# A change to a kernel

A Trainium2 kernel in Tile for eight cores. Each change is traced through the code before it is run; then its result is given, and at the end why.

## The inputs

From the reference program:

~~~python
D_MODEL = 2048
BATCH = 1
SEQ = 256
DEPTH = 2
GRID_W = 64
CTX_LEN = 256
N_MIXERS = 2
EPS = 1e-6
RWKV_HEAD = 64
RWKV_HEADS = D_MODEL // RWKV_HEAD
RWKV_LORA = max(32, int(round(1.8 * D_MODEL ** 0.5 / 32)) * 32)
RWKV_GN_EPS = 64e-5
N_SHIFT_TARGETS = 6
RET_HEADS = 8
RET_QK_HEAD = D_MODEL // RET_HEADS
RET_V_DIM = 2 * D_MODEL
RET_V_HEAD = RET_V_DIM // RET_HEADS
RET_IN_DIM = 2 * D_MODEL + 2 * RET_V_DIM
RET_CHUNK = 64
ROPE_BASE = 10000.0
N_RWKV_LAYERS = (DEPTH + N_MIXERS - 1) // N_MIXERS
N_RET_LAYERS = DEPTH // N_MIXERS
kernel_name = "hybrid_rwkv7_retention_dit_trunk"
F32 = jnp.float32
_first_inputs = setup_float32
~~~

The reference program's inputs, by name, type and shape, before any split over the cores:

~~~text
x: bfloat16 [1, 256, 2048]
c: bfloat16 [1, 2048]
ctx: bfloat16 [1, 256, 2048]
c_ctx: bfloat16 [2048]
ada_w: bfloat16 [2, 2048, 6144]
ada_b: bfloat16 [2, 6144]
norm_g: bfloat16 [2, 2048]
rk_mix: bfloat16 [1, 6, 2048]
rk_w_in: bfloat16 [1, 4, 2048, 2048]
rk_w0: bfloat16 [1, 2, 2048]
rk_w1: bfloat16 [1, 2, 2048, 96]
rk_w2: bfloat16 [1, 2, 96, 2048]
rk_a0: bfloat16 [1, 2, 2048]
rk_a1: bfloat16 [1, 2, 2048, 96]
rk_a2: bfloat16 [1, 2, 96, 2048]
rk_k_k: bfloat16 [1, 2048]
rk_k_a: bfloat16 [1, 2048]
rk_r_k: bfloat16 [1, 32, 64]
rk_ln_g: bfloat16 [1, 2048]
rk_ln_b: bfloat16 [1, 2048]
rk_w_out: bfloat16 [1, 2048, 2048]
rt_w_in: bfloat16 [1, 2048, 12288]
rt_decay_logit: bfloat16 [1, 2, 8]
rt_gn_g: bfloat16 [1, 4096]
rt_w_out: bfloat16 [1, 4096, 2048]
final_g: bfloat16 [2048]
~~~

## The kernel

This version passes the check below. Parts that the changes do not touch are left out, as marked.

~~~python
import math
import numpy as np
from concourse import mybir
import concourse.bass as bass
BF = mybir.dt.bfloat16
F16 = mybir.dt.float16
F32 = mybir.dt.float32
AF = mybir.ActivationFunctionType
OP = mybir.AluOpType
AX = mybir.AxisListType
P = 128
C8 = ("core_a", "core_b", "hbm")
GRP = [list(range(8))]
def input_shard_spec():
    return {
        "rk_w_in": (None, None, None, C8),
        "rk_w0": (None, None, C8),
        "rk_w2": (None, None, None, C8),
        "rk_a0": (None, None, C8),
        "rk_a2": (None, None, None, C8),
        "rk_k_k": (None, C8),
        "rk_k_a": (None, C8),
# ... lines 23 to 33 left out
    same = (s // 64) == (t // 64)
# ... lines 35 to 58 left out
def kernel(tc, ins, outs):
    nc = tc.nc
    V, S, PL, T = nc.vector, nc.scalar, nc.gpsimd, nc.tensor
    out = outs[0]
    early, late = _consts()
    CW = early.shape[1]
# ... lines 65 to 68 left out
    def evac(o, i):
        flip[0] ^= 1
        if flip[0]:
            V.tensor_copy(o, i)
        else:
            S.copy(o, i)
    def bcl(ap, n):
        return ap.unsqueeze(len(ap.shape)).to_broadcast(list(ap.shape) + [n])
    sb = tc.alloc_tile_pool(name="sb", bufs=1)
    pp = tc.alloc_tile_pool(name="pp", bufs=1, space=bass.MemoryType.PSUM)
    dp = sb
    def psA():
        return pp.tile([P, 512], F32, tag="pa", bufs=3, name="psa")
    def psB():
        return pp.tile([P, 512], F32, tag="pb", bufs=5, name="psb")
    def psBh(dt):
        return pp.tile([P, 1024], dt, tag="pb", bufs=5, name="psbh")
    def psX():
        return psB()
    def w4(shape, dt=BF):
        return sb.tile(shape, dt, tag="w4", bufs=8, name="w4")
    def q4(shape, dt):
        return sb.tile(shape, dt, tag="q4", bufs=6, name="q4")
    def mm_(*a, **k):
        return tc.keep_in_program_order(T.matmul(*a, **k))
    def tp_(*a, **k):
        return tc.keep_in_program_order(T.transpose(*a, **k))
    def pl_tt(*a, **k):
        return tc.keep_in_program_order(PL.tensor_tensor(*a, **k))
    def pl_ts(*a, **k):
        return tc.keep_in_program_order(PL.tensor_scalar(*a, **k))
    idb = sb.tile([P, P], BF, name="idb")
    PL.memset(idb[:], 1.0)
    PL.affine_select(out=idb[:], in_=idb[:], pattern=[[1, P]], compare_op=OP.is_equal, fill=0.0, base=0, channel_multiplier=-1)
    idh = sb.tile([P, P], F16, name="idh")
    V.tensor_copy(idh[:], idb[:])
    ones = sb.tile([P, P], BF, name="ones")
    PL.memset(ones[:], 1.0)
    xt = []
    def load_x(i):
        t = w4([P, 2048])
        src = ins["ctx"][0] if i < 2 else ins["x"][0]
        nc.sync.dma_start(out=t[:], in_=src[(i % 2) * P : (i % 2 + 1) * P, :])
        xt.append(t)
    load_x(0)
    load_x(1)
    rowsA = sb.tile([P, P], BF, tag="rowsA", bufs=1, name="rowsA")
    rowsB = sb.tile([P, P], BF, name="rowsB")
# ... lines 117 to 127 left out
    lgr = sb.tile([P, 2], BF, name="lgr")
    with nc.allow_non_contiguous_dma(reason="two decay logits"):
        nc.scalar.dma_start(out=lgr[:], in_=ins["rt_decay_logit"].rearrange("a b c -> a (b c)").to_broadcast([P, 2]))
    def load_ada(l, th):
        ws = []
        for h in range(2):
            w = w4([P, 8, 256])
            nc.sync.dma_start(
                out=w[:], in_=ins["ada_w"][l].rearrange("(k p) n -> p k n", p=P)[:, 8 * h : 8 * h + 8, bass.ds(pid * 256 + th * 2048, 256)]
            )
            ws.append(w)
        return ws
# ... lines 140 to 144 left out
    cst = sb.tile([P, CW], F16, name="cst")
    nc.sync.dma_start(out=cst[:], in_=cdram[:, :])
    win = {}
    def load_win(j):
        win[j] = []
        for h in range(2):
            w = w4([P, 8, 256])
            nc.sync.dma_start(out=w[:], in_=ins["rk_w_in"][0, j].rearrange("(k p) n -> p k n", p=P)[:, 8 * h : 8 * h + 8, :])
            win[j].append(w)
# ... lines 154 to 160 left out
    bc = sb.tile([P, 5, 256], BF, name="bc")
    w2t = sb.tile([97, 4, 256], BF, tag="w2t", bufs=1, name="w2t")
# ... lines 163 to 176 left out
    def take(n):
        a = cst[:, o[0] : o[0] + n]
        o[0] += n
        return a
    LE, LT, GT, GE = take(P), take(P), take(P), take(P)
    CIND = take(2)
    MASKF, MASKR = take(P), take(P)
    LVL = [take(64) for _ in range(6)]
    I64 = take(64)
    CNT = take(6)
    eps = {}
    for v_ in (1e-6, 64e-5, 0.0):
        t_ = sb.tile([P, 1], F32, name=f"eps{len(eps)}")
        PL.memset(t_[:], v_)
        eps[v_] = t_
    def prsqrt(o_, t, mul, add):
        n_ = t.shape[0]
        S.activation(o_, t, AF.Sqrt, scale=mul, bias=eps[add][0:n_])
        V.reciprocal(o_, o_)
    colA = sb.tile([P, P], F32, name="colA")
    colB = sb.tile([P, P], F32, name="colB")
    for rows, col in ((rowsA, colA), (rowsB, colB)):
        ps = psBh(BF)
        tp_(ps[:, 0:P], rows[:], idb[:])
        V.tensor_copy(col[:], ps[:, 0:P])
    silc = sb.tile([P, 16, 2], F16, name="silc")
    S.activation(silc[:].rearrange("p k v -> p v k"), colA[:, 0:32].rearrange("p (v k) -> p v k", v=2), AF.Silu)
    lx = sb.tile([P, 2], F32, name="lx")
    lgs = sb.tile([P, 2], F32, name="lgs")
    lneg = sb.tile([P, 2], F32, name="lneg")
    l256 = sb.tile([P, 2], F32, name="l256")
# ... lines 208 to 216 left out
    adao = sb.tile([P, 12, 2], F32, name="adao")
    ada0 = sb.tile([P, 8, 4, 2], F32, name="ada0")
    ada1 = sb.tile([P, 8, 8, 2], F32, name="ada1")
    def ada_mm(keys):
        for l, th in keys:
            w = adaw[l, th]
            ps = psB()
            for t2 in range(2):
                for kt in range(16):
                    mm_(ps[:, t2 * 2 : t2 * 2 + 2], lhsT=w[kt // 8][:, kt % 8, t2 * P : (t2 + 1) * P], rhs=silc[:, kt, :], start=(kt == 0), stop=(kt == 15))
            i0 = (l * 3 + th) * 2
            V.tensor_tensor(
                adao[:, i0 : i0 + 2, :], ps[:, 0:4].rearrange("p (t v) -> p t v", v=2), bcl(colB[:, 64 + i0 // 2 : 71 + i0 // 2 : 6], 2), op=OP.add
            )
    hT = sb.tile([P, 16, 512], F16, tag="hT", bufs=1, name="hT")
    ssq = sb.tile([P, 4], F32, name="ssq")
    dgs = sb.tile([P, 4, P], F16, tag="be", bufs=2, name="dgs")
    def xstat(n):
        jk = q4([P, 2048], F16)
        if n % 2 == 0:
            S.activation(jk[:], xt[n][:], AF.Square, accum_out=ssq[:, n : n + 1])
        else:
            V.scalar_tensor_tensor(jk[:], xt[n][:], 1.0, xt[n][:], op0=OP.mult, op1=OP.mult, accum_out=ssq[:, n : n + 1])
        prsqrt(ssq[:, n : n + 1], ssq[:, n : n + 1], 1.0 / 2048, 1e-6)
# ... lines 241 to 245 left out
    with tc.collective(replica_groups=GRP, shared_outs=[ada0[:]], sems=1) as cc:
        inc = cc.remote_dma_broadcast_einops(
            ada0[:].rearrange("p r a v -> p r (a v)"), adao[:, 0:4, :].rearrange("p a v -> p (a v)"), remote_sem=cc.sems[0], repeat="R p f -> S p R f"
        )
        cc.wait_inc(cc.sems[0], inc, acquire=[ada0[:]])
    xstat(2)
    xstat(3)
    for n in range(2, 4):
        V.tensor_scalar(dgs[:, n, :], idh[:], ssq[:, n : n + 1], None, op0=OP.mult)
    def mk_gs(nm, g_col, shift, scale):
        G = sb.tile([P, 16, 2], F32, name="Gm" + nm)
        Sh = sb.tile([P, 16, 2], F32, name="Sh" + nm)
        V.tensor_scalar(G[:].rearrange("p (r t) v -> p r t v", t=2), scale, 1.0, None, op0=OP.add)
        V.tensor_tensor(G[:], G[:], bcl(g_col, 2), op=OP.mult)
        V.tensor_copy(Sh[:].rearrange("p (r t) v -> p r t v", t=2), shift)
        return G, Sh
# ... lines 262 to 277 left out
    dxT = sb.tile([P, 16, 512], F16, tag="dxT", bufs=1, name="dxT")
    SUB = OP.subtract
    def neg(k0, k1, sl):
        V.tensor_scalar(dxT[:, k0:k1, sl], hT[:, k0:k1, sl], -1.0, None, op0=OP.mult)
    def diff(k0, k1, dst0, src0, ln):
        e = pl_tt if dst0 < 256 and k0 in (4, 8) else V.tensor_tensor
        e(dxT[:, k0:k1, dst0 : dst0 + ln], hT[:, k0:k1, src0 : src0 + ln], hT[:, k0:k1, dst0 : dst0 + ln], op=SUB)
# ... lines 285 to 300 left out
    def mixcol(j, kt):
        return colA[:, 32 + j * 16 + kt : 33 + j * 16 + kt]
    def project(j, done):
        def mix(b4):
            t = q4([P, 4, 512], F16)
            for i in range(4):
                kt = b4 * 4 + i
                if i == 0 or (i == 3 and b4 % 2):
                    V.tensor_scalar(t[:, i, :], dxT[:, kt, :], mixcol(j, kt), None, op0=OP.mult)
                elif i == 1:
                    S.activation(t[:, i, :], dxT[:, kt, :], AF.Copy, scale=mixcol(j, kt))
                else:
                    pl_ts(t[:, i, :], dxT[:, kt, :], mixcol(j, kt), 0.0, op0=OP.mult, op1=OP.add)
            V.tensor_tensor(t[:], t[:], hT[:, b4 * 4 : b4 * 4 + 4, :], op=OP.add)
            return t
        nxt = mix(0)
        yield
        pa = [psA(), psA()]
        for b4 in range(4):
            xm, nxt = nxt, (mix(b4 + 1) if b4 < 3 else None)
            for i in range(4):
                kt = b4 * 4 + i
                for n in range(4):
                    mm_(pa[n // 2][:, (n % 2) * 256 : (n % 2) * 256 + 256], lhsT=xm[:, i, n * P : (n + 1) * P], rhs=win[j][kt // 8][:, kt % 8, :], start=(kt == 0 and n % 2 == 0), stop=(kt == 15 and n % 2 == 1))
                if kt == 15:
                    done(pa)
                yield
    bg = [iter(())]
    flags = set()
    def fill(k):
        for _ in range(k):
            next(bg[0], 0)
    def need(f):
        while f not in flags:
            next(bg[0])
    def tok(dt, name, extra=(), **kw):
        return sb.tile([P, 4, *extra, 256], dt, name=name, **kw)
# ... lines 338 to 340 left out
    nrm = sb.tile([P, 16], F32, name="nrm")
    def done_k(pk):
        kkf = tok(F32, "kkf", tag="g4", bufs=2)
        sqs = sb.tile([P, 1024], F32, tag="g4", bufs=2, name="sqs")
        for h in range(2):
            pv = pk[h][:].rearrange("p (n c) -> p n c", n=2)
            S.copy(k_t[:, 2 * h : 2 * h + 2, :], pv)
            V.tensor_tensor(kkf[:, 2 * h : 2 * h + 2, :], pv, bc[:, 0:1, :].to_broadcast([P, 2, 256]), op=OP.mult)
        S.activation(sqs[:], kkf[:].rearrange("p n c -> p (n c)"), AF.Square)
        V.reduce_sum(nrm[:], sqs[:].rearrange("p (h c) -> p h c", c=64), axis=AX.X)
        V.tensor_scalar(nrm[:], nrm[:], 1e-24, None, op0=OP.max)
        prsqrt(nrm[:], nrm[:], 1.0, 0.0)
        V.tensor_tensor(kk[:].rearrange("p n (h c) -> p (n h) c", c=64), kkf[:].rearrange("p n (h c) -> p (n h) c", c=64), bcl(nrm[:], 64), op=OP.mult)
        pl_ts(nkk[:], kk[:], -0.5, 0.0, op0=OP.mult, op1=OP.add)
    r_t = tok(F16, "r_t", tag="r_t", bufs=1)
    def done_r(pr):
        for h in range(2):
            evac(r_t[:, 2 * h : 2 * h + 2, :], pr[h][:].rearrange("p (n c) -> p n c", n=2))
    v_t = None
    def done_v(pv_):
        for h in range(2):
            evac(v_t[:, 2 * h : 2 * h + 2, :], pv_[h][:].rearrange("p (n c) -> p n c", n=2))
    kds = tok(F16, "kds", tag="kds", bufs=1)
    ldum = sb.tile([P, 1], F32, name="ldum")
    def done_g(pg):
        for h in range(2):
            pvg = pg[h][:]
            sg = sb.tile([P, 512], F32, tag="ee", bufs=3, name="sg")
            S.activation(sg[:], pvg, AF.Silu)
            sgv = sg[:].rearrange("p (n c) -> p n c", n=2)
            ns = slice(2 * h, 2 * h + 2)
            pl_tt(lg_s[:, ns, :], sgv, bc[:, 3:4, :].to_broadcast([P, 2, 256]), op=OP.mult)
            rr = sb.tile([P, 2, 256], F32, tag="ee", bufs=3, name="rr")
            pl_tt(rr[:], kds[:, ns, :], r_t[:, ns, :], op=OP.mult)
            pl_tt(rr[:], rr[:], bc[:, 2:3, :].to_broadcast([P, 2, 256]), op=OP.mult)
            bsum = sb.tile([P, 8], F32, tag="bsum", bufs=2, name="bsum")
            V.reduce_sum(bsum[:], rr[:].rearrange("p n (h c) -> p (n h) c", c=64), axis=AX.X)
            V.tensor_tensor(
                rr[:].rearrange("p n (h c) -> p (n h) c", c=64), v_t[:, ns, :].rearrange("p n (h c) -> p (n h) c", c=64), bcl(bsum[:], 64), op=OP.mult
            )
            pl_tt(rr[:], rr[:], bc[:, 4:5, :].to_broadcast([P, 2, 256]), op=OP.add)
            pl_tt(ad_s[:, ns, :], rr[:], sgv, op=OP.mult)
        S.activation(ldum[:], eps[1e-6][:], AF.Sqrt)
    gk, gr = project(1, done_k), project(0, done_r)
    for _ in range(14):
        next(gk)
    hm = sb.tile([P, 16, 2, 32], F16, tag="GM0", bufs=1, name="hm")
    dm = sb.tile([P, 16, 2, 32], F16, tag="GM1", bufs=1, name="dm")
    xls = []
    for g in range(2):
        S.copy(hm[:, :, g, :], hT[:, :, bass.ds(pid * 32 + g * 256, 32)])
        S.copy(dm[:, :, g, :], dxT[:, :, bass.ds(pid * 32 + g * 256, 32)])
    lo = sb.tile([96, 4, 64], F16, name="lo")
    lora = sb.tile([97, 4, 2, 256], F16, tag="lora", bufs=1, name="lora")
    PL.memset(lora[96:97], 1.0)
    psl = psB()
    for i in range(2):
        xl = sb.tile([P, 16, 64], F16, tag=f"GM{2 + i}", bufs=1, name="xl")
        xls.append(xl)
        V.tensor_tensor(xl[:], dm[:].rearrange("p k g t -> p k (g t)"), bcl(colA[:, 32 + (4 + i) * 16 : 48 + (4 + i) * 16], 64), op=OP.mult)
        V.tensor_tensor(xl[:], xl[:], hm[:].rearrange("p k g t -> p k (g t)"), op=OP.add)
    next(gr)
    for _ in gk:
        pass
    for i in range(2):
        for d in range(2):
# ... lines 407 to 410 left out
    V.tensor_copy(lo[:, 2:4, :], psl[0:96, 128:256].rearrange("p (x t) -> p x t", t=64))
    with tc.collective(replica_groups=GRP, shared_outs=[lora[0:96]], sems=1) as cc:
        inc = cc.remote_dma_broadcast_einops(
            lora[0:96].rearrange("p x g t -> p (x g) t"), lo[:].rearrange("p x (g t) -> p (x g) t", g=2), remote_sem=cc.sems[0], repeat="R p x t -> S p x (R t)"
        )
        cc.wait_inc(cc.sems[0], inc, acquire=[lora[0:96]])
    hka = sb.tile([P, 256], F16, name="hka")
    omka = sb.tile([P, 256], F16, name="omka")
    V.tensor_scalar(hka[:], bc[:, 1, :], 0.5, None, op0=OP.mult)
    V.tensor_scalar(omka[:], bc[:, 1, :], -0.5, 1.0, op0=OP.mult, op1=OP.add)
    hc = 0.5 * math.exp(-0.5)
    hc64 = sb.tile([P, 1], F32, name="hc64")
    PL.memset(hc64[:], -64.0 * hc)
    cbias = sb.tile([P, 2, 6], F32, name="cbias")
# ... lines 425 to 428 left out
    WC = sb.tile([P, 4, 4, 2], F32, name="WC")
    tA = [sb.tile([P, 4, 2, P], BF, name=f"tA{n}") for n in range(4)]
    GM = [sb.tile([P, 8, 2, P], BF, name=f"GM{n}") for n in range(4)]
    I64b = sb.tile([P, 64], BF, name="I64b")
    V.tensor_copy(I64b[:], I64)
    I8 = I64.unsqueeze(1).to_broadcast([P, 8, 64])
    NT = [GM[n][:, :, 0, 0:64] for n in range(4)]
    MK = [GM[n][:, :, 1, 0:64] for n in range(4)]
    RB = [GM[n][:, :, 0, 64:128] for n in range(4)]
    RK = [GM[n][:, :, 1, 64:128] for n in range(4)]
    TR, Xs = NT, MK
    ALS = {}
    def b2(ap):
        return ap.unsqueeze(1).to_broadcast([P, 2, 256])
    PRE = {}
    def pre(n):
        lsl = (n // 2, slice((n % 2) * P, (n % 2) * P + P))
        pw, pa_ = psB(), psB()
        for d in range(2):
            mm_(pw[:, d * 256 : d * 256 + 256], lhsT=lora[:, d, lsl[0], lsl[1]], rhs=w2t[:, d, :], start=True, stop=True)
        tw = sb.tile([P, 2, 256], F16, tag="tw", bufs=2, name="tw")
        S.activation(tw[:].rearrange("p d c -> p (d c)"), pw[:], AF.Tanh, scale=0.5)
        for d in range(2):
            mm_(pa_[:, d * 256 : d * 256 + 256], lhsT=lora[:, 2 + d, lsl[0], lsl[1]], rhs=w2t[:, 2 + d, :], start=True, stop=True)
        ta = sb.tile([P, 2, 256], F16, tag="a_", bufs=3, name="ta")
        S.activation(ta[:].rearrange("p d c -> p (d c)"), pa_[:], AF.Tanh, scale=0.5)
        yield
        bn = sb.tile([P, 2, 256], F16, tag="a_", bufs=3, name="bn")
        V.scalar_tensor_tensor(bn[:], ta[:], 1.0, b2(nkk[:, n, :]), op0=OP.add, op1=OP.mult)
        kd = sb.tile([P, 2, 256], F16, tag="a_", bufs=3, name="kd")
        pl_tt(kd[:], ta[:], b2(hka[:]), op=OP.mult)
        pl_tt(kd[:], kd[:], b2(omka[:]), op=OP.add)
        V.tensor_tensor(kd[:], kd[:], b2(k_t[:, n, :]), op=OP.mult)
        pl_tt(kds[:, n, :], kd[:, 0, :], kd[:, 1, :], op=OP.add)
        pss = []
        for i, (mf, mr) in enumerate(((LE, GE), (LT, GT), (GT, LT))):
            ps = psB()
            mm_(ps[:, 0:256], lhsT=mf, rhs=tw[:, 0, :], start=True, stop=True)
            mm_(ps[:, 256:512], lhsT=mr, rhs=tw[:, 1, :], start=True, stop=True)
            pss.append(ps)
        psw = psB()
        for d in range(2):
            for ct in range(2):
                mm_(psw[:, (d * 2 + ct) * 2 : (d * 2 + ct) * 2 + 2], lhsT=tw[:, d, ct * P : (ct + 1) * P], rhs=CIND, start=True, stop=True)
        S.activation(WC[:, :, n, :], psw[:, 0:8].rearrange("p (a q) -> p a q", q=2), AF.Exp, scale=-hc, bias=hc64[:])
        yield
        def ex(i, sg_, tg="eb", bufs=4):
            e = sb.tile([P, 2, 256], BF, tag=tg, bufs=bufs, name=tg)
            for d in range(2):
                S.activation(e[:, d, :], pss[i][:, d * 256 : d * 256 + 256], AF.Exp, scale=sg_ * hc, bias=cbias[:, (0 if sg_ > 0 else 1), 2 * i + d : 2 * i + d + 1])
            return e
        def tmp(nm):
            return sb.tile([P, 2, 256], BF, tag=nm, bufs=4 if nm == "al" else 2, name=nm)
        al, be, ka = tmp("al"), tmp("be"), tmp("ka")
        e = ex(0, 1)
        V.tensor_tensor(be[:], e[:], bn[:], op=OP.mult)
        V.tensor_tensor(ka[:], e[:], kd[:], op=OP.mult)
        epl = ex(0, -1, "epl", 2)
        yield
        e = ex(1, -1)
        V.tensor_tensor(al[:], e[:], b2(kk[:, n, :]), op=OP.mult)
        e = ex(2, -1)
        V.tensor_tensor(bep[:, n], e[:], bn[:], op=OP.mult)
        V.tensor_tensor(kap[:, n], e[:], kd[:], op=OP.mult)
        ALS[n] = al
        PRE[n] = (epl, be, ka, tmp)
        yield
    def st2(n):
        epl, be, ka, tmp = PRE[n]
        al = ALS[n]
        ro = epl
        V.tensor_tensor(ro[:], epl[:], b2(r_t[:, n, :]), op=OP.mult)
        tB = sb.tile([P, 4, 2, P], BF, tag="tB", bufs=1, name="tB")
        for dst, pair in ((tB, (be, ka)), (tA[n], (al, ro))):
            ps = psBh(BF)
            for dc in range(4):
                for k3 in range(2):
                    tp_(ps[:, (dc * 2 + k3) * P : (dc * 2 + k3 + 1) * P], pair[k3][:, dc // 2, (dc % 2) * P : (dc % 2 + 1) * P], idb[:])
            S.copy(dst[:].rearrange("p a b t -> p (a b t)"), ps[:])
            yield
        for d in range(2):
            mask = (MASKF if d == 0 else MASKR).unsqueeze(1).to_broadcast([P, 4, P])
            ps2 = [psX(), psX()]
            for ct in range(2):
                for bk in range(2):
                    for hh in range(2):
                        for q in range(2):
                            mm_(
                                ps2[hh][q * 64 : q * 64 + 64, (ct * 2 + bk) * P : (ct * 2 + bk + 1) * P],
                                lhsT=tB[hh * 64 : hh * 64 + 64, d * 2 + ct, bk, q * 64 : q * 64 + 64],
                                rhs=tA[n][hh * 64 : hh * 64 + 64, d * 2 + ct, :, q * 64 : q * 64 + 64],
                                start=True,
                                stop=True,
                            )
            for hh in range(2):
                u0 = (d * 2 + hh) * 2
                V.tensor_tensor(
                    GM[n][:, u0 : u0 + 2].rearrange("p c b t -> p (c b) t"), ps2[hh][:, 0:512].rearrange("p (x t) -> p x t", t=P), mask, op=OP.mult
                )
            yield
    def umm(ps, lhs, rhs):
        for u in range(8):
            for q in range(2):
                qs = slice(q * 64, q * 64 + 64)
                mm_(ps[qs, u * 64 : u * 64 + 64], lhsT=lhs(u, qs), rhs=rhs(u, qs), start=True, stop=True)
    ORD = (0, 1, 3, 2)
    Tm, Tt = {}, {}
    def nlv(n, i, on_v=False):
        t = sb.tile([P, 8, 64], BF, tag="nl", bufs=4, name="nl")
        (V.tensor_tensor if on_v else pl_tt)(t[:], NT[n], LVL[i].unsqueeze(1).to_broadcast([P, 8, 64]), op=OP.mult)
        return t
    def newT(nm):
        return sb.tile([P, 8, 64], BF, tag=nm, bufs=3, name=nm)
    def v8(ps):
        return ps[:, 0:512].rearrange("p (u t) -> p u t", u=8)
    def tinit(n):
        nl = nlv(n, 0)
        Tm[n], Tt[n] = newT("Tm"), newT("Tt")
        ps = psX()
        umm(ps, lambda u, qs: nl[qs, u, :], lambda u, qs: I64b[qs, :])
        V.tensor_tensor(Tm[n][:], v8(ps), I8, op=OP.add)
        V.tensor_tensor(Tt[n][:], nl[:], I8, op=OP.add)
    def tlev_a(n, i, nl):
        ps = psX()
        umm(ps, lambda u, qs: nl[qs, u, :], lambda u, qs: Tm[n][qs, u, :])
        Y = sb.tile([P, 8, 64], BF, tag="Y", bufs=4, name="Y")
        V.tensor_tensor(Y[:], v8(ps), I8, op=OP.add)
        return Y
    def tlev_b(n, i, Y):
        p2 = psX()
        umm(p2, lambda u, qs: Y[qs, u, :], lambda u, qs: Tt[n][qs, u, :])
        if i == 5:
            evac(TR[n], v8(p2))
            return
        p1 = psX()
        umm(p1, lambda u, qs: Tt[n][qs, u, :], lambda u, qs: Y[qs, u, :])
        a, b = newT("Tm"), newT("Tt")
        S.copy(b[:], v8(p2))
        S.copy(a[:], v8(p1))
        Tm[n], Tt[n] = a, b
    def csl(hh, ct):
        return slice(ct * P + hh * 64, ct * P + hh * 64 + 64)
    UQ = [(d, hh, ct, q) for d in range(2) for ct in range(2) for hh in range(2) for q in range(2)]
    def uix(d, hh, ct):
        return (d * 2 + hh) * 2 + ct
    def mm_hk(lhs, rhs):
        ps = [psB(), psB()]
        for d, hh, ct, q in UQ:
            qs = slice(q * 64, q * 64 + 64)
            po = ps[q][hh * 64 : hh * 64 + 64, (d * 2 + ct) * 64 : (d * 2 + ct) * 64 + 64]
            pairs = list(zip(lhs(d, hh, ct, qs), rhs(d, hh, ct, qs)))
            for i_, (l_, r_) in enumerate(pairs):
                mm_(po, lhsT=l_, rhs=r_, start=(i_ == 0), stop=(i_ == len(pairs) - 1))
        return [p_[:, 0:256].rearrange("p (a t) -> p a t", a=4) for p_ in ps]
    Ahs, DWs = {}, {}
    def st_ah(n):
        ps = psX()
        for d, hh, ct, q in UQ:
            qs = slice(q * 64, q * 64 + 64)
            u = uix(d, hh, ct)
            mm_(ps[qs, u * 64 : u * 64 + 64], lhsT=TR[n][qs, u, :], rhs=ALS[n][qs, d, csl(hh, ct)], start=True, stop=True)
        Ahs[n] = sb.tile([P, 8, 64], BF, tag="Y", bufs=4, name="Ah")
        evac(Ahs[n][:], v8(ps))
        DWs[n] = sb.tile([P, 4, 2, 64], F16, tag="nl", bufs=4, name="DW")
        pl_tt(DWs[n][:], I64.unsqueeze(1).unsqueeze(1).to_broadcast([P, 4, 2, 64]), bcl(WC[:, :, n, :], 64), op=OP.mult)
    def st_p(n):
        pm = mm_hk(lambda d, hh, ct, qs: (Ahs[n][qs, uix(d, hh, ct), :],), lambda d, hh, ct, qs: (bep[qs, n, d, csl(hh, ct)],))
        for q in range(2):
            V.tensor_tensor(PT[n][:, :, q, :], pm[q], DWs[n][:, :, q, :], op=OP.add)
    def st_r(n):
        pr = mm_hk(lambda d, hh, ct, qs: (Ahs[n][qs, uix(d, hh, ct), :],), lambda d, hh, ct, qs: (RB[n][qs, uix(d, hh, ct), :],))
        for q in range(2):
            rt = tA[n][:, :, 1, q * 64 : q * 64 + 64]
            V.tensor_tensor(rt, pr[q], rt, op=OP.add)
    v_t = tok(F16, "v_t", tag="v_t", bufs=1)
    lg_s, ad_s = q4([P, 4, 256], F32), q4([P, 4, 256], F32)
    xoTs = []
    def ada_gen():
        for l, th in ((0, 2), (1, 0), (1, 1), (1, 2)):
# ... lines 608 to 617 left out
            V.tensor_tensor(
                adao[:, i0 : i0 + 2, :], ps[:, 0:4].rearrange("p (t v) -> p t v", v=2), bcl(colB[:, 64 + i0 // 2 : 71 + i0 // 2 : 6], 2), op=OP.add
            )
        ps = pp.tile([P, 1024], BF, tag="pa", bufs=3, name="psxo")
        for kt in range(16):
            tp_(ps[:, kt * 64 : kt * 64 + 64], xo[:, kt * P : (kt + 1) * P], idb[0:64, 0:64])
        xoTs.append(sb.tile([P, 16, 64], BF, name="xoT"))
        S.copy(xoTs[0][:].rearrange("p k t -> p (k t)"), ps[:])
# ... lines 626 to 632 left out
        for i_, _ in enumerate(ada_gen()):
# ... lines 634 to 643 left out
    gate0 = sb.tile([P, 16, 2], F32, name="gate0")
    gate1 = sb.tile([P, 16, 2], F32, name="gate1")
    gsv = []
    def ada_bcast():
        with tc.collective(replica_groups=GRP, shared_outs=[ada1[:]], sems=1) as cc:
            inc = cc.remote_dma_broadcast_einops(
                ada1[:].rearrange("p r a v -> p r (a v)"), adao[:, 4:12, :].rearrange("p a v -> p (a v)"), remote_sem=cc.sems[0], repeat="R p f -> S p R f"
            )
            cc.wait_inc(cc.sems[0], inc, acquire=[ada1[:]])
        V.tensor_copy(gate0[:].rearrange("p (r t) v -> p r t v", t=2), ada1[:, :, 0:2, :])
        V.tensor_copy(gate1[:].rearrange("p (r t) v -> p r t v", t=2), ada1[:, :, 6:8, :])
        gsv[:] = mk_gs("1", colB[:, 16:32], ada1[:, :, 2:4, :], ada1[:, :, 4:6, :])
    def vsl(qs, n, hh, ct):
        return v_t[qs, n, ct * P + hh * 64 : ct * P + hh * 64 + 64]
    TX = TR
    def st_x(n):
        ps = psX()
        umm(ps, lambda u, qs: MK[n][qs, u, :], lambda u, qs: vsl(qs, n, (u // 2) % 2, u % 2))
        evac(Xs[n], v8(ps))
    def st_tx(n):
        ps = psX()
        umm(ps, lambda u, qs: TR[n][qs, u, :], lambda u, qs: Xs[n][qs, u, :])
        evac(TX[n], v8(ps))
    def st_g(n):
        pg_ = mm_hk(
            lambda d, hh, ct, qs: (kap[qs, n, d, csl(hh, ct)], bep[qs, n, d, csl(hh, ct)]),
            lambda d, hh, ct, qs: (vsl(qs, n, hh, ct), TX[n][qs, uix(d, hh, ct), :]),
        )
        for q in range(2):
            evac(Gs[n][:, :, q, :], pg_[q])
    def tgen(pair):
        for n in pair:
            tinit(n)
            yield
        for i in range(1, 6):
            Ys = {}
            for x_, n in enumerate(pair):
                Ys[n] = tlev_a(n, i, nlv(n, i, x_ == 0))
                yield
            for n in pair:
                tlev_b(n, i, Ys[n])
                yield
    PT = [sb.tile([P, 4, 2, 64], F16, name=f"PT{n}") for n in range(4)]
    Gs = {}
    def post(pair):
        if pair[0] == 0:
            g01 = sb.tile([P, 2, 4, 2, 64], F32, tag="lora", bufs=1, name="g01")
            Gs[0], Gs[1] = g01[:, 0], g01[:, 1]
        else:
            for n, t in ((2, "tB"), (3, "w2t")):
                Gs[n] = sb.tile([P, 4, 2, 64], F32, tag=t, bufs=1, name="gs")[:]
        for n in pair:
            st_ah(n)
            yield
            st_x(n)
            yield
        for n in pair:
            st_tx(n)
            yield
            st_p(n)
            yield
        for n in pair:
            st_g(n)
            yield
    Sst = [{}, {}]
    def scan(s0, s1):
        for s in range(s0, s1):
            for d in range(2):
                c = s if d == 0 else (3 - s if s < 4 else 11 - s)
                n, q = c // 2, c % 2
                Sn = sb.tile([P, 2, 64], BF, name=f"S{d}_{s + 1}")
                G_ = Gs[n][:, d * 2 : d * 2 + 2, q, :]
                if s == 0:
                    V.tensor_copy(Sn[:], G_)
                else:
                    ps = psB()
                    for ct in range(2):
                        for hh in range(2):
                            hs = slice(hh * 64, hh * 64 + 64)
                            mm_(ps[hs, ct * 64 : ct * 64 + 64], lhsT=PT[n][hs, d * 2 + ct, q, :], rhs=Sst[d][s][hs, ct, :], start=True, stop=True)
                    V.tensor_tensor(Sn[:], ps[:, 0:128].rearrange("p (a t) -> p a t", a=2), G_, op=OP.add)
                Sst[d][s + 1] = Sn
            yield
    po1 = [None, None]
    def st_o1(n):
# ... lines 729 to 731 left out
        for ct in range(2):
            for hh in range(2):
                for q in range(2):
# ... lines 735 to 737 left out
                    for d in range(2):
                        mm_(po, lhsT=RK[n][qs, uix(d, hh, ct), :], rhs=vsl(qs, n, hh, ct), start=(d == 0), stop=False)
                        mm_(po, lhsT=RB[n][qs, uix(d, hh, ct), :], rhs=TX[n][qs, uix(d, hh, ct), :], start=False, stop=(d == 1))
    def side(pair):
        for n in pair:
            st_r(n)
            yield
        for n in pair:
            st_o1(n)
            yield
    yT = sb.tile([P, 2, 512], BF, tag="yT", bufs=1, name="yT")
# ... lines 749 to 768 left out
    def o_a(h):
        oc = hv[h]["oc"] = sb.tile([P, 4, 2, 64], F32, tag="ee", bufs=3, name="oc")
        for hh in range(2):
            S.copy(oc[:, :, hh, :], hv[h]["pso"][hh][:, 0:256].rearrange("p (c t) -> p c t", t=64))
        hv[h]["o4"] = oc[:].rearrange("p c h t -> p (c h) t")
        hv[h]["of"] = oc[:].rearrange("p c h t -> p (c h t)")
        V.tensor_tensor(hv[h]["of"], hv[h]["of"], po1[h][:], op=OP.add)
    def o_b(h):
        mu = hv[h]["mu"] = sb.tile([P, 8], F32, tag="mu", bufs=2, name="mu")
        V.reduce_sum(mu[:], hv[h]["o4"], axis=AX.X)
    def o_c(h):
        o4 = hv[h]["o4"]
        V.scalar_tensor_tensor(o4, bcl(hv[h]["mu"][:], 64), 1.0 / 64, o4, op0=OP.mult, op1=OP.subtract)
        sq = hv[h]["sq"] = sb.tile([P, 8, 64], F32, tag="kds" if h else "r_t", bufs=1, name="osq")
        S.activation(sq[:], o4, AF.Square)
    def o_d(h):
        va = hv[h]["va"] = sb.tile([P, 8], F32, tag="va", bufs=2, name="va")
        V.reduce_sum(va[:], hv[h]["sq"][:], axis=AX.X)
        S.activation(va[:], va[:], AF.Sqrt, scale=1.0 / 64, bias=eps[64e-5][:])
    def o_d2(h):
        lg = lg_s[:, 2 * h : 2 * h + 2, :].rearrange("p n c -> p (n c)")
        V.scalar_tensor_tensor(hv[h]["of"], hv[h]["of"], -1.0, lg, op0=OP.mult, op1=OP.mult)
    def o_e(h):
        va = hv[h]["va"]
        V.reciprocal(va[:], va[:])
        V.tensor_tensor(hv[h]["o4"], hv[h]["o4"], bcl(va[:], 64), op=OP.mult)
    def o_f(h):
        yb = sb.tile([P, 512], BF, tag="eb", bufs=4, name="yb")
        V.tensor_tensor(yb[:], hv[h]["of"], ad_s[:, 2 * h : 2 * h + 2, :].rearrange("p n c -> p (n c)"), op=OP.add)
        ps = psBh(BF)
        for ct in range(2):
            for n2 in range(2):
                tp_(ps[:, (ct * 2 + n2) * P : (ct * 2 + n2 + 1) * P], yb[:, n2 * 256 + ct * P : n2 * 256 + (ct + 1) * P], idb[:])
        S.copy(yT[:, :, h * 256 : (h + 1) * 256], ps[:, 0:512].rearrange("p (c t) -> p c t", c=2))
    def outs(h):
        o_pso(h)
        o_a(h)
        yield
        o_b(h)
        o_c(h)
        yield
        o_d2(h)
        o_d(h)
        yield
        o_e(h)
        yield
        o_f(h)
        yield
    def inter(*gw):
        live = [(iter(g_), w) for g_, w in gw]
        while live:
            nxt_ = []
            for g_, w in live:
                ok = True
                for _ in range(w):
                    if next(g_, "end") == "end":
                        ok = False
                        break
                if ok:
                    nxt_.append((g_, w))
            live = nxt_
    def seq(*gs_):
        for g_ in gs_:
            yield from g_
    def filler(k):
        while True:
            fill(k)
            yield
    def with_fill(g_, k):
        for _ in g_:
            fill(k)
            yield
    def now(f, *a):
        f(*a)
        yield
    for _ in range(4):
        next(gr)
    inter((gr, 3), (pre(0), 1))
    next(gv)
    inter((with_fill(st2(0), 2), 1), (pre(1), 1))
    inter((with_fill(st2(1), 2), 1), (pre(3), 1))
    lt = w4([P, 512], F16)
    nc.sync.dma_start(out=lt[:], in_=cdram2[:, 0:512])
    DIFF = lt[:]
    dmk = sb.tile([P, 4, 256], F16, name="dmk")
    l16 = sb.tile([P, 1], F32, name="l16")
    PL.memset(l16[:], -math.log(16.0))
    V.tensor_scalar(l256[:], l256[:], -math.log(16.0), None, op0=OP.add)
    d2 = sb.tile([P, 512], F32, tag="ee", bufs=3, name="d2")
    d3 = sb.tile([P, 512], F32, tag="ee", bufs=3, name="d3")
# ... lines 859 to 866 left out
    S.activation(dml, d2[:], AF.Exp, bias=l16[:])
    inter((with_fill(tgen((0, 1)), 1), 2), (seq(st2(3), pre(2), st2(2)), 1))
    need("v")
    inter((seq(post((0, 1)), scan(0, 4), side((0, 1)), now(need, "g"), outs(0)), 1), (with_fill(tgen((3, 2)), 1), 1))
    need("g")
    wo = []
    for ct in range(2):
        w = w4([P, 2048])
# ... lines 875 to 878 left out
    def load_qk(lst, base):
        for h in range(2):
            w = w4([P, 8, 256])
            nc.sync.dma_start(out=w[:], in_=rw[:, 8 * h : 8 * h + 8, bass.ds(pid * 256 + base, 256)])
            lst.append(w)
    def load_vg(eng, lst, base):
        for h in range(4):
            w = w4([P, 4, 512])
            eng.dma_start(out=w[:], in_=rw[:, 4 * h : 4 * h + 4, bass.ds(pid * 512 + base, 512)])
            lst.append(w)
    load_qk(wk, 2048)
    load_vg(nc.sync, wv, 4096)
    load_qk(wq, 0)
    ys = sb.tile([P, 16, 512], BF, tag="dxT", bufs=1, name="ys")
    rec = sb.tile([P, 2, 2, 8, 8, 32], BF, tag="hT", bufs=1, name="rec")
    x1h = sb.tile([P, 2, 16, 32], BF, tag="v_t", bufs=1, name="x1h")
    rs1 = sb.tile([P, 2, 32], F32, tag="rowsA", bufs=1, name="rs1")
    G1, S1 = gsv
    h1T = [[sb.tile([P, 8, 256], F16, tag=f"GM{i}", bufs=1, name="h1T") for i in range(2)], [q4([P, 8, 256], F16) for i in range(2)]]
    def evac_g(o_, i_, sc):
        flip[0] ^= 1
        if flip[0]:
            V.tensor_scalar(o_, i_, sc, None, op0=OP.mult)
        else:
            S.activation(o_, i_, AF.Copy, scale=sc)
    def wout(cc, g):
        for dt in range(16):
            if dt % 2 == 0:
                pa = psA()
            for ct in range(2):
                mm_(
                    pa[:, (dt % 2) * 256 : (dt % 2) * 256 + 256], lhsT=wo[ct][:, dt * P : (dt + 1) * P], rhs=yT[:, ct, g * 256 : (g + 1) * 256], start=(ct == 0), stop=(ct == 1)
                )
            if dt % 2:
                for i in range(2):
                    evac_g(ys[:, dt - 1 + i, g * 256 : (g + 1) * 256], pa[:, i * 256 : i * 256 + 256], gate0[:, dt - 1 + i, g : g + 1])
                yield
            if dt % 8 == 7:
                c = dt // 8
                cc.remote_dma_broadcast_einops(
                    rec[:, g, c], ys[:, 8 * c : 8 * c + 8, g * 256 : (g + 1) * 256], remote_sem=cc.sems[g * 2 + c], rearrange="R p x (S t) -> S p R x t"
                )
    def xnext(cc, g):
        pst = psB()
        sq1 = sb.tile([P, 16, 32], BF, tag="tw", bufs=2, name="sq1")
        h1 = sb.tile([P, 16, 32], F16, tag="a_", bufs=3, name="h1")
        x1g = sb.tile([P, 16, 32], F32, tag="ee", bufs=3, name="x1g")
        pss = []
        for c in range(2):
            ks = slice(8 * c, 8 * c + 8)
            ps = psB()
            pss.append(ps)
            mm_(ps[:, 0:256], lhsT=idb[:], rhs=xoTs[0][:, ks, g * 32 : g * 32 + 32], start=True, stop=False)
            cc.wait_inc(cc.sems[g * 2 + c], 16, acquire=[rec[:, g, c]])
            for r in range(8):
                mm_(ps[:, 0:256], lhsT=idb[:], rhs=rec[:, g, c, r], start=False, stop=(r == 7))
            pv = ps[:, 0:256].rearrange("p (x t) -> p x t", t=32)
            S.activation(sq1[:, ks, :], pv, AF.Square, scale=1.0 / math.sqrt(2048.0))
            V.tensor_tensor(x1g[:, ks, :], pv, bcl(G1[:, ks, g], 32), op=OP.mult)
            for kt in range(8 * c, 8 * c + 8):
                mm_(pst[:, 0:32], lhsT=ones[:], rhs=sq1[:, kt, :], start=(kt == 0), stop=(kt == 15))
            yield
        prsqrt(rs1[:, g, :], pst[:, 0:32], 1.0, 1e-6)
        for c in range(2):
            ks = slice(8 * c, 8 * c + 8)
            V.tensor_tensor(x1g[:, ks, :], x1g[:, ks, :], rs1[:, g, :].unsqueeze(1).to_broadcast([P, 8, 32]), op=OP.mult)
            V.tensor_tensor(h1[:, ks, :], x1g[:, ks, :], bcl(S1[:, ks, g], 32), op=OP.add)
            cc.remote_dma_broadcast_einops(h1T[g][c][:], h1[:, ks, :], remote_sem=cc.sems[4 + g * 2 + c], repeat="R p x t -> S p x (R t)")
            yield
        if g == 1:
            for c in range(2):
                ks = slice(8 * c, 8 * c + 8)
                pv = pss[c][:, 0:256].rearrange("p (x t) -> p x t", t=32)
                S.copy(x1h[:, 0, ks, :], pv)
                V.tensor_tensor(x1h[:, 1, ks, :], pv, x1h[:, 0, ks, :], op=OP.subtract)
    def hsl(kt, g, a, b):
        return h1T[g][kt // 8][:, kt % 8, a:b]
    psk, psv = [None, None], [None] * 4
    def ret(g):
        psk[g] = psA()
        psv[2 * g], psv[2 * g + 1] = psB(), psB()
        if g:
            psk.append(psA())
        for kt in range(16):
            st, sp = kt == 0, kt == 15
            for ct in range(2):
                mm_(
                    psk[g][:, ct * 256 : ct * 256 + 256], lhsT=wk[kt // 8][:, kt % 8, ct * P : (ct + 1) * P], rhs=hsl(kt, g, 0, 256), start=(st and ct == 0), stop=(sp and ct == 1)
                )
            for n in range(2):
                mm_(psv[g * 2 + n][:], lhsT=hsl(kt, g, n * P, (n + 1) * P), rhs=wv[kt // 4][:, kt % 4, :], start=st, stop=sp)
            if g:
                for ct in range(2):
                    mm_(
                        psk[2][:, ct * 256 : ct * 256 + 256], lhsT=wq[kt // 8][:, kt % 8, ct * P : (ct + 1) * P], rhs=hsl(kt, g, 0, 256), start=(st and ct == 0), stop=(sp and ct == 1)
                    )
            yield
    kT = sb.tile([P, 2, 2, 256], F16, tag="kds", bufs=1, name="kT")
    vv = q4([P, 4, 512], F16)
    with tc.collective(replica_groups=GRP, shared_outs=[rec[:]] + [t[:] for hg in h1T for t in hg], sems=8) as cc:
        inter((wout(cc, 0), 1), (post((3, 2)), 1))
        inter((seq(scan(4, 7), side((3, 2))), 1))
        inter((xnext(cc, 0), 1), (outs(1), 1))
        for _ in wout(cc, 1):
            pass
        for c in range(2):
            cc.wait_inc(cc.sems[4 + c], 16, acquire=[h1T[0][c][:]])
        for _ in ret(0):
            pass
        S.copy(kT[:, :, 0, :], psk[0][:].rearrange("p (c t) -> p c t", c=2))
        for n in range(2):
            evac(vv[:, n, :], psv[n][:])
        for _ in xnext(cc, 1):
            pass
        for ct in range(2):
            V.tensor_copy(ldum[:], wo[ct][:, 0:1])
        for c in range(2):
            cc.wait_inc(cc.sems[6 + c], 16, acquire=[h1T[1][c][:]])
    load_vg(nc.sync, wg, 8192)
    for h in range(4):
        w = w4([P, 2048])
        nc.sync.dma_start(out=w[:], in_=ins["rt_w_out"][0].rearrange("(c p) n -> p c n", p=P)[:, h, :])
        wro.append(w)
    lt = q4([P, 512], F16)
    nc.sync.dma_start(out=lt[:], in_=cdram2[:, 512:1024])
    COS, SIN = lt[:, 0:256], lt[:, 256:512]
    gnb = sb.tile([P, 512], BF, tag="be", bufs=2, name="gnb")
    nc.sync.dma_start(out=gnb[:], in_=ins["rt_gn_g"][:, :].to_broadcast([P, 512]))
    qT = sb.tile([P, 2, 256], F16, tag="Tm", bufs=3, name="qT")
    for _ in ret(1):
        pass
    psq = psk[2]
    def rope(dst, a, b):
        ts = [sb.tile([P, 256], F32, tag="nl", bufs=4, name="rp") for _ in range(4)]
        V.tensor_tensor(ts[0][:], a, COS, op=OP.mult)
        V.tensor_tensor(ts[1][:], b, SIN, op=OP.mult)
        V.tensor_tensor(ts[2][:], a, SIN, op=OP.mult)
        V.tensor_tensor(ts[3][:], b, COS, op=OP.mult)
        V.tensor_tensor(dst(0), ts[0][:], ts[1][:], op=OP.subtract)
        V.tensor_tensor(dst(1), ts[2][:], ts[3][:], op=OP.add)
# ... lines 1019 to 1024 left out
    for n in range(2):
        for kt in range(16):
            mm_(psg[n][:], lhsT=hsl(kt, 1, n * P, (n + 1) * P), rhs=wg[kt // 4][:, kt % 4, :], start=(kt == 0), stop=(kt == 15))
        sg = sb.tile([P, 512], F32, tag="ee", bufs=3, name="sg2")
# ... lines 1029 to 1032 left out
    sm = sb.tile([P, 4, 256], BF, tag="yT", bufs=1, name="sm")
    for m2 in range(2):
        ps = psB()
# ... lines 1036 to 1039 left out
    y2T = sb.tile([P, 4, 256], BF, tag="kds", bufs=1, name="y2T")
# ... lines 1041 to 1044 left out
    for n in range(2):
        os_ = sb.tile([P, 1], F32, tag="os_", bufs=2, name="os_")
        jk = sb.tile([P, 512], BF, tag="eb", bufs=4, name="jk2")
        S.activation(jk[:], psos[n][:], AF.Square, accum_out=os_[:])
        prsqrt(os_[:], os_[:], 1.0 / 512, 1e-6)
        y2 = sb.tile([P, 512], BF, tag="tw", bufs=2, name="y2")
        V.scalar_tensor_tensor(y2[:], psos[n][:], os_[:], sgs[n][:], op0=OP.mult, op1=OP.mult)
        ps = psBh(BF)
# ... lines 1053 to 1055 left out
    zr = sb.tile([P, 2, 4096], BF, tag="dxT", bufs=1, name="zr")
    zs = zr[:, 0].rearrange("p (k t) -> p k t", t=256)
    rec2 = zr[:, 1].rearrange("p (c r k t) -> p c r k t", c=2, r=8, k=8)
    fin = sb.tile([P, 8, 512], BF, tag="hT", bufs=1, name="fin")
    zf = sb.tile([P, 16, 32], BF, tag="a_", bufs=3, name="zf")
    sq2 = sb.tile([P, 16, 32], BF, tag="tw", bufs=2, name="sq2")
    zt = sb.tile([P, 512], BF, tag="eb", bufs=4, name="zt")
    with tc.collective(replica_groups=GRP, shared_outs=[rec2, fin[:]], sems=3) as cc:
# ... lines 1064 to 1076 left out
        for c in range(2):
            ks = slice(8 * c, 8 * c + 8)
            ps = psB()
            for i in range(2):
                mm_(ps[:, 0:256], lhsT=idb[:], rhs=x1h[:, i, ks, :], start=(i == 0), stop=False)
            cc.wait_inc(cc.sems[c], 16, acquire=[rec2[:, c]])
            for r in range(8):
                mm_(ps[:, 0:256], lhsT=idb[:], rhs=rec2[:, c, r], start=False, stop=(r == 7))
# ... lines 1085 to 1093 left out
        rs2 = sb.tile([P, 1], F32, name="rs2")
# ... lines 1095 to 1097 left out
        inc = cc.remote_dma_broadcast_einops(fin[:], zt[:], remote_sem=cc.sems[2], repeat="R p f -> S p R f")
        cc.wait_inc(cc.sems[2], inc, acquire=[fin[:]])
    ov = out[0].rearrange("(r t) (q f) -> q t r f", t=32, q=4)
    for qd in range(4):
# ... lines 1102 to 1105 left out
~~~

## The check

Each version is built for the chip and then run in the instruction-level simulator with its race detector on. The run must end, and the outputs must be finite and agree with the reference within bounds. A version can fail by a data race, a semaphore race, a deadlock, NaN or inf, wrong values, a read of memory that it has not written, or a refusal by the build. The simulator fills memory that was never written with NaN and refuses most reads of bytes that still belong to an earlier tile. Tile gives a tile its slot at its first write; tiles of one tag take their slots in the order in which the code first writes them, while other ready work may be reordered; a deadlock over slots is found when the kernel is built. The race detector takes semaphore waits and drains, with what follows from them, as order. Queue order serves between TensorE's matmuls and transposes, except in the row-tile case below; on another engine it does not order a compute instruction's write after an earlier compute instruction's read, whatever the distance. It also counts as data races, when nothing orders them, two engines on one PSUM bank and 32-partition quadrant, reads included; two matmuls from different row tiles of one tiling mode into one bank and quadrant; and two Pool instructions in which different Q7 cores both read or both write the same 16 partitions, the cores being counted from each operand's start partition. A wait on an engine's compute instruction covers its earlier compute instructions. Most reads of SBUF or PSUM bytes last written under another tensor's name are refused, padding included.

## Change 1, to the kernel above

~~~diff
--- before.py
+++ after.py
@@ -369,17 +369,17 @@
             S.activation(sg[:], pvg, AF.Silu)
             sgv = sg[:].rearrange("p (n c) -> p n c", n=2)
             ns = slice(2 * h, 2 * h + 2)
-            pl_tt(lg_s[:, ns, :], sgv, bc[:, 3:4, :].to_broadcast([P, 2, 256]), op=OP.mult)
+            V.tensor_tensor(lg_s[:, ns, :], sgv, bc[:, 3:4, :].to_broadcast([P, 2, 256]), op=OP.mult)
             rr = sb.tile([P, 2, 256], F32, tag="ee", bufs=3, name="rr")
-            pl_tt(rr[:], kds[:, ns, :], r_t[:, ns, :], op=OP.mult)
-            pl_tt(rr[:], rr[:], bc[:, 2:3, :].to_broadcast([P, 2, 256]), op=OP.mult)
+            V.tensor_tensor(rr[:], kds[:, ns, :], r_t[:, ns, :], op=OP.mult)
+            V.tensor_tensor(rr[:], rr[:], bc[:, 2:3, :].to_broadcast([P, 2, 256]), op=OP.mult)
             bsum = sb.tile([P, 8], F32, tag="bsum", bufs=2, name="bsum")
             V.reduce_sum(bsum[:], rr[:].rearrange("p n (h c) -> p (n h) c", c=64), axis=AX.X)
             V.tensor_tensor(
                 rr[:].rearrange("p n (h c) -> p (n h) c", c=64), v_t[:, ns, :].rearrange("p n (h c) -> p (n h) c", c=64), bcl(bsum[:], 64), op=OP.mult
             )
-            pl_tt(rr[:], rr[:], bc[:, 4:5, :].to_broadcast([P, 2, 256]), op=OP.add)
-            pl_tt(ad_s[:, ns, :], rr[:], sgv, op=OP.mult)
+            V.tensor_tensor(rr[:], rr[:], bc[:, 4:5, :].to_broadcast([P, 2, 256]), op=OP.add)
+            V.tensor_tensor(ad_s[:, ns, :], rr[:], sgv, op=OP.mult)
         S.activation(ldum[:], eps[1e-6][:], AF.Sqrt)
     gk, gr = project(1, done_k), project(0, done_r)
     for _ in range(14):
@@ -542,7 +542,7 @@
     def v8(ps):
         return ps[:, 0:512].rearrange("p (u t) -> p u t", u=8)
     def tinit(n):
-        nl = nlv(n, 0)
+        nl = nlv(n, 0, n > 1)
         Tm[n], Tt[n] = newT("Tm"), newT("Tt")
         ps = psX()
         umm(ps, lambda u, qs: nl[qs, u, :], lambda u, qs: I64b[qs, :])
@@ -590,7 +590,7 @@
         Ahs[n] = sb.tile([P, 8, 64], BF, tag="Y", bufs=4, name="Ah")
         evac(Ahs[n][:], v8(ps))
         DWs[n] = sb.tile([P, 4, 2, 64], F16, tag="nl", bufs=4, name="DW")
-        pl_tt(DWs[n][:], I64.unsqueeze(1).unsqueeze(1).to_broadcast([P, 4, 2, 64]), bcl(WC[:, :, n, :], 64), op=OP.mult)
+        (V.tensor_tensor if n > 1 else pl_tt)(DWs[n][:], I64.unsqueeze(1).unsqueeze(1).to_broadcast([P, 4, 2, 64]), bcl(WC[:, :, n, :], 64), op=OP.mult)
     def st_p(n):
         pm = mm_hk(lambda d, hh, ct, qs: (Ahs[n][qs, uix(d, hh, ct), :],), lambda d, hh, ct, qs: (bep[qs, n, d, csl(hh, ct)],))
         for q in range(2):
@@ -678,7 +678,7 @@
         for i in range(1, 6):
             Ys = {}
             for x_, n in enumerate(pair):
-                Ys[n] = tlev_a(n, i, nlv(n, i, x_ == 0))
+                Ys[n] = tlev_a(n, i, nlv(n, i, x_ == 0 or pair[0]))
                 yield
             for n in pair:
                 tlev_b(n, i, Ys[n])
@@ -867,8 +867,7 @@
     S.activation(dml, d2[:], AF.Exp, bias=l16[:])
     inter((with_fill(tgen((0, 1)), 1), 2), (seq(st2(3), pre(2), st2(2)), 1))
     need("v")
-    inter((seq(post((0, 1)), scan(0, 4), side((0, 1)), now(need, "g"), outs(0)), 1), (with_fill(tgen((3, 2)), 1), 1))
-    need("g")
+    need("ada")
     wo = []
     for ct in range(2):
         w = w4([P, 2048])
@@ -976,15 +975,15 @@
     kT = sb.tile([P, 2, 2, 256], F16, tag="kds", bufs=1, name="kT")
     vv = q4([P, 4, 512], F16)
     with tc.collective(replica_groups=GRP, shared_outs=[rec[:]] + [t[:] for hg in h1T for t in hg], sems=8) as cc:
-        inter((wout(cc, 0), 1), (post((3, 2)), 1))
-        inter((seq(scan(4, 7), side((3, 2))), 1))
-        inter((xnext(cc, 0), 1), (outs(1), 1))
-        for _ in wout(cc, 1):
-            pass
+        inter(
+            (seq(post((0, 1)), scan(0, 4), side((0, 1)), now(need, "g"), outs(0), wout(cc, 0), xnext(cc, 0)), 1),
+            (seq(with_fill(tgen((3, 2)), 1), post((3, 2)), scan(4, 7)), 1),
+        )
         for c in range(2):
             cc.wait_inc(cc.sems[4 + c], 16, acquire=[h1T[0][c][:]])
-        for _ in ret(0):
+        for _ in seq(side((3, 2)), outs(1)):
             pass
+        inter((ret(0), 1), (wout(cc, 1), 1))
         S.copy(kT[:, :, 0, :], psk[0][:].rearrange("p (c t) -> p c t", c=2))
         for n in range(2):
             evac(vv[:, n, :], psv[n][:])
~~~

### Trace

1. The hunks in order.
   - `done_g`: five `pl_tt` calls become `V.tensor_tensor`, on `lg_s`, `ad_s` (tag q4) and `rr` (tag ee).
   - `tinit`: `nlv(n, 0, n > 1)`, so the level mask for chunks 2 and 3 runs on Vector (tag nl).
   - `st_ah`: the `DWs[n]` product goes to Vector for n > 1 (tag nl).
   - `tgen`: `x_ == 0 or pair[0]`, which gives Vector to both members of pair (3,2).
   - Before the loads: the large `inter` and `need("g")` go, and `need("ada")` comes.
   - Collective body: `post((0,1))` through `xnext(cc,0)` run beside `tgen((3,2))`, `post((3,2))` and `scan(4,7)`. Then come the waits on sems 4 and 5, `side((3,2))`, `outs(1)`, and `ret(0)` beside `wout(cc,1)`. Tags touched include GM0, GM1, hT, dxT, pa, pb and w4.

2. Legality of the moved operations. `lg_s` is F32 from F32 `sgv` and BF `bc`. `rr` is F32 from F16 `kds` and `r_t`. `DWs` is F16 from F16 `I64` and F32 `WC`. All lie in SBUF and start at partition 0. The Trainium skill's Vector engine page warns of a hang when two SBUF inputs start in different quadrants; here both start in quadrant 0. Every `rr` operation now follows another on Vector, where the same page says the DRAIN does not protect a read after a write. These are Tile-traced accesses, so each gets its semaphore.

3. `x_ == 0 or pair[0]`, by values. Pair (0,1): x_=0 gives True, and x_=1 gives 0, hence Pool, as before. Pair (3,2): True, then 3, hence Vector. The operands of `nlv` do not change, so neither do the values.

4. Trip count of the new `inter`. The first stream yields 10 (post) + 4 (scan) + 4 (side) + 1 + 5 (outs) + 8 (wout) + 4 (xnext) = 36. The second yields 2 + 20 (tgen) + 10 (post) + 3 (scan) = 35. So trip 1 is `st_ah(0)` with `tinit(3)`. Trip 19 is `need("g")`, trips 25 to 32 are `wout`, `post((3,2))` occupies 23 to 32, and `scan(4,7)` 33 to 35.
   - Does `scan(4,7)` read a state not yet made? `Sst[d][4]` is made at trip 14.
   - At s=4, d=0 gives c=4, n=2; d=1 gives c=7, n=3. At s=6 these are c=6, n=3 and c=5, n=2. `Gs[2]` and `Gs[3]` were filled by trip 32.

5. Tags Y and nl (4 buffers each). `Ahs[0]` and `Ahs[1]` live until `st_r` at trips 15 and 16, and `tlev_a` takes two Y per level: four. `Ahs[3]` first appears at trip 23, after those two are finished. DW 0 and 1 end at `st_p`, and nl adds two per level. Neither ring is over-held.

6. Tags GM0, GM1, hT, dxT. `h1T[0]` shares GM0 and GM1 with `GM[0]` and `GM[1]`, which are now read after the `with` line. `rec` shares hT and `ys` shares dxT with buffers that `project` for g may still read there. Is a slot wanted too early?
   - The first writes through these tiles are the broadcasts in `wout(cc,0)` (trip 25 on) and `xnext(cc,0)` (trip 33 on).
   - By then `side((0,1))` (trip 18) has read `GM[0]` and `GM[1]` for the last time, and `now(need, "g")` (trip 19) has exhausted the g projection.
   - A ready signal for the shared outputs must follow the releases of those slots. None of the readers it follows waits on this collective, so it can be placed late without a cycle.

7. The q4 tag inside the same collective. `lg_s`, `ad_s` and any remaining `mix` tiles of g are now written after the `with` line, while `h1T[1]` takes two q4 slots.
   - Count: 2 for `h1T[1]`, 2 for `mix`, 2 for `lg_s` and `ad_s`, exactly 6; `vv` comes after the mixes.
   - If entry itself counted as a first write of all the shared outputs together, `h1T[1]` would precede g's `mix` in q4 while `rec` waited on that `mix`. Taken at the printed broadcasts, the order is g's tiles first, then `h1T[1]`. This stays the weakest point, since the entry's own accesses are not printed.

8. `need("ada")`. `bg_all`, which sets the flags, is left out, so its position before g cannot be read. `G1, S1 = gsv` requires `ada_bcast` to have run, which this flag is named for.

9. w4 (8 buffers). `wo` 2, `wk` 2, `wv` 4, `wq` 2 make ten, and `wq` waits for the release of `wo` after the `ldum` copies, before `ret(1)`. Weights of g still held merely delay the last `wv` loads, which `ret(0)` first needs after g. Closing this rests on g's weights having been loaded ahead of `wo`; that call is among the omitted lines.

10. PSUM. In `xnext(cc,0)` pb holds at most `pst` and two `ps`. The other stream is then in `scan`, with one `psB` per direction, each drained by its own Vector add. In `ret(0)` beside `wout(cc,1)`, pa holds `psk[0]` and two rotating `psA`, pb holds two `psv`. `po1[1]` has been freed by `o_a(1)`.
    - Groups of different tiles stay in separate banks, so the `first_mm` clearing on the Trainium skill's PSUM page touches no other tile's open group. `wout`'s two halves are consecutive groups in one bank.

11. Remaining tags. `oc(0)`, `x1g(0)`, `oc(1)` follow one another in ee. The osq tile for h=1 (kds) precedes `kT`. `x1h` (v_t) is written in `xnext(cc,1)`, after `st_o1` for n=3 and 2. The last broadcast of `wout` stands after its final yield, and `inter` runs it on the call that ends the generator.

12. Semaphores. Sems 0 to 3 are raised in `wout`, 4 to 7 in `xnext`, one broadcast and one wait of 16 each, on the same indices as before. The wait on sems 4 and 5 now comes before `side((3,2))`, but the peers' sends precede that point in their own code, so no core waits on work behind its own wait.

13. Weighing. No wrong index, uninitialised read or unordered access was found. The riskiest new access is the peers' write into `h1T[0]` and `rec` over GM0, GM1 and hT. It is closed by `side((0,1)), now(need, "g")` standing before `wout(cc, 0)` in the same `seq`. The forecast is a pass; a slot deadlock at the collective's entry is the main alternative.

Verdict before the run: it passes the check (chance of passing: 57 in 100).

### Result

The version deadlocked.

~~~text
concourse.bass_interp.DeadlockException: Deadlock detected!
Tile rec_2166 (needed by I-2175, InstRemoteDMABroadcastHostgenTriggerAnt from kernel.py::977) is waiting for a slot of tag 'hT' of pool 'sb' (bufs=1); all of that tag's slots are held by hT_230.
Tile h1T_2169 (needed by I-2175, InstRemoteDMABroadcastHostgenTriggerAnt from kernel.py::977) is waiting for a slot of tag 'GM0' of pool 'sb' (bufs=1); all of that tag's slots are held by GM0_678.
Tile h1T_2170 (needed by I-2175, InstRemoteDMABroadcastHostgenTriggerAnt from kernel.py::977) is waiting for a slot of tag 'GM1' of pool 'sb' (bufs=1); all of that tag's slots are held by GM1_679.
Tile w4_2159 (needed by I-2160, InstDMACopy from kernel.py::886) is waiting for a slot of tag 'w4' (without tag= or offset=, a tile's tag is its name) of pool 'sb' (bufs=8); all of that tag's slots are held by w4_177, w4_2145, w4_2147, w4_2149, w4_2151, w4_2153, w4_2155, w4_2157.
Tile nl_3146 (needed by I-3147, InstTensorTensor from kernel.py::538) is waiting for a slot of tag 'nl' (without tag= or offset=, a tile's tag is its name) of pool 'sb' (bufs=4); all of that tag's slots are held by nl_2736, nl_2798, nl_2943, nl_2984.
If the tiles on a line above must be live at the same time, raise bufs= for their tag or give some of them another tag.
Core 0, ins I-2162, InstDMACopy from kernel.py::881 deadlocked waiting for instruction I-2160, InstDMACopy from kernel.py::886 to start in instruction I-2162
Core 0, ins I-2164, InstDMACopy from kernel.py::881 deadlocked waiting for instruction I-2162, InstDMACopy from kernel.py::881 to start in instruction I-2164
Core 0, ins I-2357, InstTensorScalarPtr from kernel.py::309 deadlocked waiting for instruction I-2175, InstRemoteDMABroadcastHostgenTriggerAnt from kernel.py::977 to start in instruction I-2357
Core 0, ins I-2358, InstActivation from kernel.py::311 deadlocked waiting for instruction I-2175, InstRemoteDMABroadcastHostgenTriggerAnt from kernel.py::977 to start in instruction I-2358
[cut]
~~~

## Trying a fix

Step 7's alternative is what happened. Entry trigger I-2175 (line 977) wants hT for rec_2166, GM0 and GM1 for h1T_2169 and h1T_2170; g's mix instructions I-2357 and I-2358 wait for it. The w4 and nl lines likely follow; the message is cut.

~~~diff
--- before.py
+++ after.py
@@ -975,9 +975,9 @@
     kT = sb.tile([P, 2, 2, 256], F16, tag="kds", bufs=1, name="kT")
     vv = q4([P, 4, 512], F16)
+    tail = seq(with_fill(tgen((3, 2)), 1), post((3, 2)), scan(4, 7))
+    for _ in seq(post((0, 1)), scan(0, 4), side((0, 1)), now(need, "g"), outs(0)):
+        next(tail, 0)
     with tc.collective(replica_groups=GRP, shared_outs=[rec[:]] + [t[:] for hg in h1T for t in hg], sems=8) as cc:
-        inter(
-            (seq(post((0, 1)), scan(0, 4), side((0, 1)), now(need, "g"), outs(0), wout(cc, 0), xnext(cc, 0)), 1),
-            (seq(with_fill(tgen((3, 2)), 1), post((3, 2)), scan(4, 7)), 1),
-        )
+        inter((seq(wout(cc, 0), xnext(cc, 0)), 1), (tail, 1))
         for c in range(2):
             cc.wait_inc(cc.sems[4 + c], 16, acquire=[h1T[0][c][:]])
~~~

The loop runs the first 24 trips, so the g projection and every use of GM[0] and GM[1] precede the entry, and `tail` resumes at trip 25 in the same interleaving. In q4, `lg_s`, `ad_s` and the two `h1T[1]` tiles need four of six slots. The remaining risk is a second fault in w4, pb or pa in the untested overlap of `ret(0)` with `wout(cc, 1)`; the recount found none, so a pass is likely. Chance of passing: 80 in 100.

The patched version passed the check.

The pass confirms that moving the entry behind the first 24 trips cures the fault; it does not prove the tries' reading of the w4 and nl lines. The patched version was not run on a chip. The order of work written inside the change stays, and both overlaps remain; only the entry, with its ready signal, now stands later in the code. "every use of `GM[0]` and `GM[1]`" leans on `o_pso`, which is left out.

## Why change 1 failed

Entering `tc.collective` is itself the first use of every tile in `shared_outs` that nothing has written before it, so it takes their slots there; the rule comes from the message. A tile of the same tag whose first write stands later in the code queues behind it. Before the change, `post((0, 1))`, `side((0, 1))` and `need("g")` all stood before the `with`, so the old readers had finished without needing anything from entry.

On a chip. The build stops while the instructions are being ordered, so no program exists and nothing reaches a chip.

The trace in hindsight. Step 6 went wrong: "The first writes through these tiles are the broadcasts in `wout(cc,0)`", with a ready signal that "can be placed late without a cycle". Entry was assumed to claim nothing. Its premise that none of the readers waits on this collective is false: I-2357 and I-2358, in `mix`, wait for I-2175. That the wait goes through q4 is inferred, because the message does not name that tag; `mix` writes only a q4 tile, and `h1T[1]` takes two q4 slots. Step 7 then weighed the right alternative but reasoned from the printed broadcasts. It kept entry as "the weakest point", although the `with` line passes `shared_outs=[rec[:]] + [t[:] for hg in h1T for t in hg]` in print.

Step 13 closed the riskiest access by the order inside `seq`, which governs the broadcasts and not the entry.

Step 12 treated `cc.wait_inc` as a wait ahead of `side((3,2))`. By default it executes nothing, and later accesses to the `acquire=` buffers wait. The trip counts 36 and 35 in step 4 stand, and the 24 trips moved ahead of the entry follow from them.

To carry over. When a change moves work into a `tc.collective` block, treat entry as the first use of every tile in `shared_outs` that nothing has written before it. Check whether any old reader of those slots is left after entry in the code. Where all of the tag's other slots are held too, such a reader is safe only if neither it nor the work it depends on has to wait for entry. One way to such a wait is a first write to a tile that shares a tag with a tile claimed at entry, as `mix`'s q4 tile does.
